# A change to a kernel

A Trainium2 kernel in raw Bass for eight cores. Each change is traced through the code before it is run; then its result is given, and at the end why.

## The reference

~~~python
import jax, jax.numpy as jnp
from jax import lax
import numpy as np
D_MODEL = 1024
BATCH = 8
SEQ = 2048
DEPTH = 1
DEC_BATCH = 128
DEC_SEQ = 1
PAST_LEN = 16384
PAGE_SIZE = 128
EXPAND = 2
D_MIX = EXPAND * D_MODEL
D_POOL = D_MIX // 2
D_RET = D_MIX - D_POOL
POOL_WINDOWS = (2, 4, 8, 16)
N_POOL_GROUPS = len(POOL_WINDOWS)
POOL_GROUP = D_POOL // N_POOL_GROUPS
POOL_BUF = max(POOL_WINDOWS) - 1
N_HEADS = 8
HEAD_DIM = D_RET // N_HEADS
D_IN_PROJ = 2 * D_POOL + 4 * D_RET
N_META = 16
CHUNK = 128
ROPE_BASE = 10000.0
EPS = 1e-6
kernel_name = "hymba_pool_retention_step"
def rms_norm(x, w):
    xf = x.astype(jnp.float32)
    y = xf * lax.rsqrt(jnp.mean(xf * xf, axis=-1, keepdims=True) + EPS)
    return (y * w.astype(jnp.float32)).astype(x.dtype)
def retention_log_decay():
    return jnp.log(1.0 - 2.0 ** (-5.0 - jnp.arange(N_HEADS, dtype=jnp.float32)))
def rotary(x, pos):
    half = HEAD_DIM // 2
    inv = ROPE_BASE ** (-jnp.arange(half, dtype=jnp.float32) / half)
    ang = pos.astype(jnp.float32)[:, None] * inv[None, :]
    cos, sin = jnp.cos(ang), jnp.sin(ang)
    x1, x2 = x[..., :half], x[..., half:]
    return jnp.concatenate([x1 * cos - x2 * sin, x1 * sin + x2 * cos], axis=-1)
def split_heads(t):
    b, L, _ = t.shape
    return t.reshape(b, L, N_HEADS, HEAD_DIM).transpose(0, 2, 1, 3)
def layer_inputs(h, norm_w, w_in, pos):
    hn = rms_norm(h, norm_w)
    proj = hn @ w_in
    o1 = D_POOL
    o2 = 2 * D_POOL
    o3 = o2 + D_RET
    o4 = o3 + D_RET
    o5 = o4 + D_RET
    u, gp, q, k, v, gr = jnp.split(proj, [o1, o2, o3, o4, o5], axis=-1)
    q = rotary(split_heads(q).astype(jnp.float32), pos)
    k = rotary(split_heads(k).astype(jnp.float32), pos) * (HEAD_DIM ** -0.5)
    v = split_heads(v).astype(jnp.float32)
    return u, gp, q, k, v, gr
def pool_mixer(u, buf, pos, w_grp, scale):
    b, L, _ = u.shape
    ext = jnp.concatenate([buf, u], axis=1).astype(jnp.float32)
    c = jnp.concatenate([jnp.zeros((b, 1, D_POOL), jnp.float32), jnp.cumsum(ext, axis=1)], axis=1)
    end = c[:, POOL_BUF + 1:]
    parts = []
    for g, w in enumerate(POOL_WINDOWS):
        sl = slice(g * POOL_GROUP, (g + 1) * POOL_GROUP)
        start = c[:, POOL_BUF + 1 - w: POOL_BUF + 1 - w + L, sl]
        cnt = jnp.minimum(pos + 1, w).astype(jnp.float32)[None, :, None]
        parts.append((end[..., sl] - start) / cnt)
    pooled = jnp.concatenate(parts, axis=-1) - u.astype(jnp.float32)
    pooled = pooled.reshape(b, L, N_POOL_GROUPS, POOL_GROUP)
    mixed = jnp.einsum("blgc,gcd->blgd", pooled, w_grp.astype(jnp.float32)).reshape(b, L, D_POOL)
    mixed = mixed * scale.astype(jnp.float32)
    return mixed.astype(u.dtype), ext[:, -POOL_BUF:].astype(u.dtype)
def retention_block(S, q, k, v, log_g):
    L = q.shape[2]
    idx = jnp.arange(L, dtype=jnp.float32)
    diff = idx[:, None] - idx[None, :]
    dmask = jnp.where(diff >= 0, jnp.exp(log_g[:, None, None] * jnp.maximum(diff, 0.0)), 0.0)
    scores = jnp.einsum("bhld,bhmd->bhlm", q, k) * dmask[None]
    inner = jnp.einsum("bhlm,bhmv->bhlv", scores, v)
    q_dec = q * jnp.exp(log_g[:, None] * (idx[None, :] + 1.0))[None, :, :, None]
    cross = jnp.einsum("bhld,bhdv->bhlv", q_dec, S)
    k_dec = k * jnp.exp(log_g[:, None] * (L - 1.0 - idx[None, :]))[None, :, :, None]
    S_new = jnp.exp(log_g * L)[None, :, None, None] * S + jnp.einsum("bhld,bhlv->bhdv", k_dec, v)
    return S_new, inner + cross
def retention_prompt(q, k, v, log_g):
    b, h, L, d = q.shape
    S0 = jnp.zeros((b, h, d, d), jnp.float32)
    S, o_meta = retention_block(S0, q[:, :, :N_META], k[:, :, :N_META], v[:, :, :N_META], log_g)
    n_chunks = (L - N_META) // CHUNK
    def to_chunks(t):
        return t[:, :, N_META:].reshape(b, h, n_chunks, CHUNK, d).transpose(2, 0, 1, 3, 4)
    def step(s, xs):
        return retention_block(s, xs[0], xs[1], xs[2], log_g)
    S, o_chunks = lax.scan(step, S, (to_chunks(q), to_chunks(k), to_chunks(v)))
    o_rest = o_chunks.transpose(1, 2, 0, 3, 4).reshape(b, h, n_chunks * CHUNK, d)
    return S, jnp.concatenate([o_meta, o_rest], axis=2)
def merge_branches(pool_o, gp, ret_o, gr, ret_norm_w, w_out):
    b, h, L, d = ret_o.shape
    rn = ret_o * lax.rsqrt(jnp.mean(ret_o * ret_o, axis=-1, keepdims=True) + EPS)
    rn = rn.transpose(0, 2, 1, 3).reshape(b, L, D_RET) * ret_norm_w.astype(jnp.float32)
    ret_y = (rn * jax.nn.silu(gr.astype(jnp.float32))).astype(pool_o.dtype)
    pool_y = pool_o * jax.nn.silu(gp)
    return jnp.concatenate([pool_y, ret_y], axis=-1) @ w_out
def setup_inputs(seed: int = 0) -> dict:
    key = jax.random.key(seed)
    ks = jax.random.split(key, 12)
    f32 = jnp.float32
    nrm = jax.random.normal
    return {
        "x_prompt": nrm(ks[0], (BATCH, SEQ, D_MODEL), f32),
        "x_sample": nrm(ks[1], (DEC_BATCH, DEC_SEQ, D_MODEL), f32),
        "state_ret": nrm(ks[2], (DEPTH, DEC_BATCH, N_HEADS, HEAD_DIM, HEAD_DIM), f32),
        "state_pool": nrm(ks[3], (DEPTH, DEC_BATCH, POOL_BUF, D_POOL), f32),
        "meta_tokens": nrm(ks[4], (N_META, D_MODEL), f32),
        "norm_w": 1.0 + 0.1 * nrm(ks[5], (DEPTH, D_MODEL), f32),
        "w_in": nrm(ks[6], (DEPTH, D_MODEL, D_IN_PROJ), f32) * D_MODEL ** -0.5,
        "w_pool": nrm(ks[7], (DEPTH, N_POOL_GROUPS, POOL_GROUP, POOL_GROUP), f32) * POOL_GROUP ** -0.5,
        "pool_scale": 1.0 + 0.1 * nrm(ks[8], (DEPTH, D_POOL), f32),
        "ret_norm_w": 1.0 + 0.1 * nrm(ks[9], (DEPTH, D_RET), f32),
        "w_out": nrm(ks[10], (DEPTH, D_MIX, D_MODEL), f32) * D_MIX ** -0.5,
        "final_norm_w": 1.0 + 0.1 * nrm(ks[11], (D_MODEL,), f32),
    }
def reference(x_prompt, x_sample, state_ret, state_pool, meta_tokens, norm_w, w_in, w_pool,
              pool_scale, ret_norm_w, w_out, final_norm_w):
    log_g = retention_log_decay()
    b_p = x_prompt.shape[0]
    meta = jnp.broadcast_to(meta_tokens.astype(x_prompt.dtype)[None], (b_p, N_META, D_MODEL))
    h_p = jnp.concatenate([meta, x_prompt], axis=1)
    pos_p = jnp.arange(h_p.shape[1], dtype=jnp.int32)
    h_s = x_sample
    pos_s = PAST_LEN + jnp.arange(x_sample.shape[1], dtype=jnp.int32)
    ret_p, ret_s, buf_p_list, buf_s_list = [], [], [], []
    for l in range(DEPTH):
        u, gp, q, k, v, gr = layer_inputs(h_p, norm_w[l], w_in[l], pos_p)
        buf0 = jnp.zeros((b_p, POOL_BUF, D_POOL), u.dtype)
        pool_o, buf_p = pool_mixer(u, buf0, pos_p, w_pool[l], pool_scale[l])
        S_p, ret_o = retention_prompt(q, k, v, log_g)
        h_p = h_p + merge_branches(pool_o, gp, ret_o, gr, ret_norm_w[l], w_out[l])
        u, gp, q, k, v, gr = layer_inputs(h_s, norm_w[l], w_in[l], pos_s)
        pool_o, buf_s = pool_mixer(u, state_pool[l].astype(u.dtype), pos_s, w_pool[l], pool_scale[l])
        S_s, ret_o = retention_block(state_ret[l].astype(jnp.float32), q, k, v, log_g)
        h_s = h_s + merge_branches(pool_o, gp, ret_o, gr, ret_norm_w[l], w_out[l])
        ret_p.append(S_p)
        ret_s.append(S_s)
        buf_p_list.append(buf_p)
        buf_s_list.append(buf_s)
    y_prompt = rms_norm(h_p, final_norm_w)[:, N_META:]
    y_sample = rms_norm(h_s, final_norm_w)
    ret_state_prompt = jnp.stack(ret_p, axis=0).astype(state_ret.dtype)
    ret_state_sample = jnp.stack(ret_s, axis=0).astype(state_ret.dtype)
    pool_buf_prompt = jnp.stack(buf_p_list, axis=0).astype(state_pool.dtype)
    pool_buf_sample = jnp.stack(buf_s_list, axis=0).astype(state_pool.dtype)
    return (y_prompt, y_sample, ret_state_prompt, ret_state_sample, pool_buf_prompt, pool_buf_sample)
~~~

## The kernel

This version passes the check below. Parts that the changes do not touch are left out, as marked.

~~~python
from contextlib import ExitStack
import numpy as np
import concourse.bass as bass
import concourse.mybir as mybir
from concourse.bass_utils import run_bass_kernel_spmd
F32 = mybir.dt.float32
BF16 = mybir.dt.bfloat16
ALU = mybir.AluOpType
AF = mybir.ActivationFunctionType
D = 1024
NH = 8
HD = 128
SEQ = 2048
NMETA = 16
NS = 16
PAST = 16384
EPS = 1e-6
NT = SEQ // 128
# ... lines 19 to 25 left out
class Task:
    def __init__(self, eng, fn, reads, writes, sem, cost, size, bias):
        self.eng, self.fn, self.reads, self.writes = eng, fn, list(reads), list(writes)
        self.sem, self.cost, self.size, self.bias = sem, cost, size, bias
        self.pre, self.suc = set(), set()
        self.queue, self.qsuc = None, []
class Prog:
# ... lines 33 to 43 left out
    def sb(self, name, shape, dt):
        return self.stack.enter_context(self.nc.sbuf_tensor(name, list(shape), dt))
    def ps(self, name, shape, dt):
        return self.stack.enter_context(self.nc.psum_tensor(name, list(shape), dt))
    def op(self, eng, fn, reads=(), writes=(), sem=None, cost=0.2, size=0, bias=0.0, queue=None, pad=0.0):
        t = Task(eng, fn, reads, writes, sem, cost, size, bias)
        t.pad = pad
        if queue is not None:
            t.queue = self.heads.get(queue)
            self.heads[queue] = t
        self.tasks.append(t)
        return t
# ... lines 56 to 199 left out
    def place(self, t):
        def name(b):
            return "b%d" % b.i if isinstance(b, Bank) else b
        eng, sem = t.eng, t.sem
        rds, wrs = [name(b) for b in t.reads], [name(b) for b in t.writes]
        semkey = sem or eng
# ... lines 206 to 216 left out
        if eng == "pool" and sem is None:
            add(("pool", self.cnt.get("pool", 0)))
        w = self.waited[eng]
        for k, v in deps.items():
            if w.get(k, 0) < v:
                self.streams[eng].append(("wait", k, v))
# ... lines 223 to 225 left out
        self.streams[eng].append(("ins", t.fn, semkey, inc))
# ... lines 227 to 232 left out
    def finish(self):
        for k, v in self.cnt.items():
            if self.waited["sp"].get(k, 0) < v:
                self.streams["sp"].append(("wait", k, v))
                self.waited["sp"][k] = v
    def emit(self):
# ... lines 239 to 262 left out
        def _(e):
            run(e, "sp")
HBM = 320e3
MARGIN = 0.4
SLACK = {"pe": 0.15, "act": 0.1, "dve": 0.1, "pool": 0.05, "sp": 0.05}
def c_pe(n, cols):
    return n * (max(cols / 2400.0, 0.025) + 0.0025)
def c_act(n, cols, ptr=0, acc=0):
    c = 0.186 + cols * 0.000833 + 0.093 * ptr + 0.21 * acc
    return c + (n - 1) * (c - 0.105)
def c_dve(n, cols, rate=1.0, ptr=0):
    c = 0.150 + cols / (960.0 * rate) + 0.06 * ptr
    return c + (n - 1) * (c - 0.075)
class Buf:
    def __init__(self, ap, k):
        self.ap = ap
        self.k = list(k)
TX = 4
NG = 4
WORD = (10, 11, 6, 7, 8, 9, 4, 5, 2, 3, 0, 1)
def build_program():
    nc = bass.Bass("TRN2", target_bir_lowering=False)
    def din(name, shape):
        return nc.dram_tensor(name, list(shape), F32, kind="ExternalInput").ap()
    def dout(name, shape):
        return nc.dram_tensor(name, list(shape), F32, kind="ExternalOutput").ap()
    x = din("x", [SEQ, D])
    meta = din("meta", [NMETA, D])
    xs = din("xs", [NS, D])
    S_in = din("S_in", [NH, HD, NS, HD])
    pool_in = din("pool_in", [NS * 15, D])
    w_in = din("w_in", [12, 128, 8 * 512])
    w_pool = din("w_pool", [4, 256, 256])
# ... lines 296 to 301 stand in the diff
    y = dout("y", [SEQ, D])
    ys = dout("ys", [NS, D])
    Sp = dout("Sp", [NH, HD, HD])
    Ss = dout("Ss", [NH, HD, NS, HD])
    pbp = dout("pbp", [15, D])
    pbs = dout("pbs", [NS, 15, D])
    P = Prog(nc)
    TM = 48
    w_in_bf = P.sb("w_in_bf", [128, 12, 8, 512], BF16)
# ... lines 311 to 313 left out
    normw = pack[:, 0:8]
# ... lines 315 to 318 left out
    band = pack[:, 176:496].bitcast(BF16)
# ... lines 320 to 322 left out
    xA_t = P.sb("xA", [128, D], F32)
    xr_t = P.sb("xr", [128, D], F32)
    F0_t = P.sb("F0", [128, D], F32)
    F1_t = P.sb("F1", [128, 512], F32)
    hn_t = P.sb("hn", [128, D], BF16)
    W0 = P.sb("W0", [128, D], BF16)
# ... lines 329 to 335 stand in the diff
    v_t = P.sb("v", [128, D], BF16)
    sgp_t = P.sb("sgp", [128, D], BF16)
    G_t = P.sb("G", [128, D], BF16)
    ry_t = P.sb("ry", [128, D], BF16)
    yT_t = P.sb("yT", [128, 2 * D], BF16)
    S_f32 = P.sb("S_f32", [128, D], F32)
    S_bf = P.sb("S_bf", [128, D], BF16)
# ... lines 343 to 349 stand in the diff
    sgrs = P.sb("sgrs", [128, 128], BF16)
    oT = P.sb("oT", [128, 128], F32)
    sm = P.sb("sm", [128, 32], F32)
    ss_x, rs_x, ss_r, rs_r = sm[:, 0:4], sm[:, 4:8], sm[:, 8:16], sm[:, 16:24]
    ss_f, rs_f, ss_s, rs_s = sm[:, 24:28], sm[:, 28:29], sm[:, 29:30], sm[:, 30:31]
# ... lines 355 to 360 left out
    def wo(i):
        return Buf(w_out_bf[:, i, :], ["wo%d" % i, "wo%db" % i])
    def wof(i):
        return Buf(w_out_bf[:, i, :].bitcast(F32), ["wo%d" % i, "wo%db" % i])
    def wof2(i):
        return Buf(w_out_bf[:, i:i + 2, :].rearrange("p a b -> p (a b)").bitcast(F32),
# ... lines 367 to 369 left out
    def sc(a, n):
        return Buf(scr[:, a * 512:(a + n) * 512], sck(a, n))
    def scy(a):
        return Buf(scr[:, a * 512:(a + 4) * 512], sck(a, 4))
    def scf(a, n):
        return Buf(scr[:, a * 512:(a + n) * 512].bitcast(F32), sck(a, n))
    xA = Buf(xA_t[:, :], ["xA", "xAs", "xAm", "xAh"])
    xr = Buf(xr_t[:, :], ["xr0", "xr1", "xr2", "xr3"])
    xrb = xr_t[:].bitcast(BF16)
    F0h = [Buf(F0_t[:, 0:512], ["f0a"]), Buf(F0_t[:, 512:1024], ["f0b"])]
    F1 = Buf(F1_t[:, :], ["f1"])
    Fsets = ([(F0h[0], F1), (wof(12), wof(13)), (wof(14), wof(15))], [(F0h[0], F1), (F0h[1], F1)], [(F0h[0], F1)])
    Fmode, fr = [0], [0]
    def nextF():
        fs = Fsets[Fmode[0]]
        fr[0] += 1
# ... lines 386 to 404 stand in the diff
    sgB = {}
    yTB = {}
    for t in range(1, NT + 1):
        if t <= 3:
            o = 4 * (t - 1)
            GB[t], kdB[t], vB[t] = wo(o), wo(o + 1), wo(o + 2)
            sgB[t] = wo(11 + t)
            yTB[t] = (Buf(yT_t[:, :], yTk), scy(0), scy(4))[t - 1]
        else:
            GB[t], vB[t] = Buf(G_t[:, :], ["GA", "GB"]), Buf(v_t[:, :], ["vA", "vB"])
            sgB[t] = Buf(sgp_t[:, :], ["sgA", "sgB"])
            kdB[t] = Buf(kd_t[:, :], ["kdA", "kdB"])
            yTB[t] = Buf(yT_t[:, :], yTk)
    csB = {t: Buf(csb[t % 4][:, :], ["cs%d" % (t % 4)]) for t in range(NT + 1)}
    csB[0] = Buf(xr_t[:, 768:896], ["xr3"])
# ... lines 420 to 423 left out
    def dma(eng, out, in_, reads, writes, nbytes, sem=None, bias=0.0, queue=None, pad=0.0):
        if sem is None:
            uniq[0] += 1
            sem = "d_u%d" % uniq[0]
        return P.op(eng, lambda e: e.dma_start(out=out, in_=in_), reads=reads, writes=writes, sem=sem,
                    cost=0.6 if eng == "pool" else 0.5, size=nbytes, bias=bias, queue=queue, pad=pad)
# ... lines 430 to 436 stand in the diff
        dma("pool", w_in_bf[:, blk, k0:k1, :].rearrange("p a b -> p (a b)"), w_in[blk, :, k0 * 512:k1 * 512], behind,
# ... lines 438 to 457 stand in the diff
                r = None
                for kc in range(a, a + 4):
                    w = w_out_bf[:, kc, :]
                    r = e.tensor_scalar(out=w, in0=w, scalar1=retwc[:, kc - 8:kc - 7], scalar2=None, op0=ALU.mult)
                return r
            P.op("dve", f, reads=["retwc"] + WOK[2 * a:2 * a + 8], writes=WOK[2 * a:2 * a + 8], cost=c_dve(4, D, 4))
    def rstd(ss, rs, c0, n, r0, r1, inv_n, ssk, rsk, i0=None, behind=()):
        i0 = r0 if i0 is None else i0
        P.op("dve", lambda e: e.tensor_scalar(out=rs[r0:r1, c0:c0 + n], in0=ss[i0:i0 + r1 - r0, c0:c0 + n], scalar1=inv_n,
                                              scalar2=EPS, op0=ALU.mult, op1=ALU.add), reads=[ssk] + list(behind), writes=[rsk],
# ... lines 468 to 471 left out
    def load_x(t, dst, queue=None, behind=()):
        dma("pool" if queue else "sp", dst.ap, x[(t - 1) * 128:t * 128, :], behind, dst.k, 1 << 19,
            None if queue or dst is not xA else "d_xA", queue=queue)
    def load_cs(t, queue=None, behind=()):
        T = tT(t)
        dma("pool" if queue else "sp", csB[t].ap[:T, :], c_cs[t, 0:T, :], behind, csB[t].k, 1 << 16,
            None if queue else "d_cs%d" % (t % 4), queue=queue)
    def A1(t, xb, hb):
        T = tT(t)
        c = t % 4
        P.op("act", lambda e: e.activation(out=hb.ap[:T, :], in_=xb.ap[:T, :], func=AF.Square,
# ... lines 483 to 488 stand in the diff
    def tr_mm(T, src, c0=0, c1=8):
        b = Bank()
        def tr(e):
            r = None
            for c in range(c0, c1):
# ... lines 494 to 498 left out
    def dtr(src, dst, dk, sem):
        P.op("sp", lambda e: e.dma_start_transpose(out=dst.rearrange("p (c t) -> p c t", c=8), in_=src.ap),
             reads=src.k, writes=dk, sem=sem, cost=0.6, size=1 << 19)
    def A2(t, hb):
        T = tT(t)
        d = hnT[t]
        if t > NG:
            dtr(hb, d.ap, d.k, "d_th%d" % (t % 2))
            return
        n = 5 if t == 1 else 8
        b = tr_mm(T, hb, 0, n)
        def ev(e):
            r = None
            for kc in range(n):
                r = e.tensor_scalar(out=d.ap[:, kc * T:(kc + 1) * T], in0=bkb(b)[:, kc * T:(kc + 1) * T],
                                    scalar1=normw[:, kc:kc + 1], scalar2=None, op0=ALU.mult)
            return r
        P.op("dve", ev, reads=[b, "normw"], writes=d.k[:1] if n < 8 else d.k, cost=c_dve(n, T))
        if n < 8:
            b2 = tr_mm(T, hb, n, 8)
            def ev2(e):
                r = None
                for kc in range(n, 8):
                    r = e.activation(out=d.ap[:, kc * T:(kc + 1) * T], in_=bkb(b2)[:, kc * T:(kc + 1) * T],
                                     func=AF.Copy, scale=normw[:, kc:kc + 1])
                return r
            P.op("act", ev2, reads=[b2, "normw"], writes=d.k[1:], cost=c_act(8 - n, T, ptr=1))
    def pj_mm(t, c0):
# ... lines 527 to 529 left out
        blk = c0 // 512
        for half in ((0, 1) if blk == WORD[0] and t <= NG else (None,)):
            def mm(e, half=half):
                r = None
                for kc in range(4 * (half or 0), 4 if half == 0 else 8):
                    r = e.matmul(bk(b)[:T, :], lhsT=h.ap[:, kc * T:(kc + 1) * T],
                                 rhs=w_in_bf[:, blk, kc, :], start=(kc == 0), stop=(kc == 7))
                return r
            P.op("pe", mm, reads=h.k + wk(blk, half) + ([b] if half else []), writes=[b],
                 cost=c_pe(8 if half is None else 4, 512))
        return b
    def gp_mm(t, fcs, blk0=2):
        T, w = tT(t), 128 if t else NS
# ... lines 543 to 545 left out
        def mm(e):
            r = None
            for i, fc in enumerate(fcs):
                for kc in range(8):
                    r = e.matmul(bk(b)[:, i * w:(i + 1) * w],
                                 lhsT=w_in_bf[:, blk0 + fc // 4, kc, fc % 4 * 128:(fc % 4 + 1) * 128],
                                 rhs=h.ap[:, kc * T:kc * T + w], start=(kc == 0), stop=(kc == 7))
# ... lines 553 to 555 left out
    def act_ev(dst, dk, src, sk, n, func=AF.Copy):
        P.op("act", lambda e: e.activation(out=dst() if callable(dst) else dst, in_=src(), func=func),
             reads=sk, writes=dk, cost=c_act(1, n))
    def rotary(t, which, hh):
# ... lines 560 to 577 left out
        sinb = cs.ap[:T, 64:128].unsqueeze(1).broadcast_to([T, 4, 64])
        def rot(e):
            e.scalar_tensor_tensor(out=f1[:, :, 0, :], in0=f0[:, :, 1, :], scalar=-1.0, in1=sinb,
                                   op0=ALU.mult, op1=ALU.mult)
            return e.tensor_tensor(out=f1[:, :, 1, :], in0=f0[:, :, 0, :], in1=sinb, op=ALU.mult)
        P.op("dve", rot, reads=Fa.k + cs.k, writes=Fb.k, cost=c_dve(2, 256))
        P.op("dve", lambda e: e.tensor_tensor(out=f0, in0=f0, in1=cosb, op=ALU.mult),
             reads=Fa.k + Fb.k + cs.k, writes=Fa.k, cost=c_dve(1, 512))
        P.op("dve", lambda e: e.tensor_tensor(out=dst, in0=Fa.ap[:T, :], in1=Fb.ap[:T, :], op=ALU.add),
             reads=Fa.k + Fb.k, writes=dk, cost=c_dve(1, 512))
    def p_u(t):
        T = tT(t)
        for hh in range(2):
            b = pj_mm(t, hh * 512)
            sl = slice(hh * 512, (hh + 1) * 512)
            if t in (0, NT):
                R = NS if t == 0 else 128
                Fa, _ = nextF()
                act_ev(Fa.ap[:R, :], Fa.k, lambda b=b: bk(b)[:R, :], [b], 512)
                if t == 0:
                    dma("sp", pbs[:, 14, sl], Fa.ap[0:NS, :], Fa.k, [], 1 << 15)
                else:
                    dma("sp", pbp[:, sl], Fa.ap[113:128, :], Fa.k, [], 1 << 15)
            act_ev(uB[t].ap[:T, sl], [uB[t].k[hh]], lambda b=b: bk(b)[:T, :], [b], 512)
    def p_gp(t):
        T = tT(t)
        for hh in range(2):
            b = gp_mm(t, range(4 * hh, 4 * hh + 4))
            if t:
                act_ev(sgB[t].ap[:, hh * 512:(hh + 1) * 512], [sgB[t].k[hh]], lambda b=b: bk(b), [b], 512, AF.Silu)
# ... lines 608 to 623 left out
    qTb = Buf(qT_t[:, :], ["qT"])
    kTb = Buf(kT_t[:, :], ["kT"])
    W0k = ["W0A", "W0B"]
    def tr_to(t, src, dst, sem):
        if t >= TX:
            dtr(src, dst.ap, dst.k, sem)
            return
        b = tr_mm(128, src)
        act_ev(dst.ap, dst.k, lambda: bkb(b), [b], D)
    def att_dS(t):
        kb, vb = kdB[t], vB[t]
        r0, r1 = (0, 128) if t else (32, 32 + NMETA)
        out = []
        for g in range(2):
# ... lines 638 to 640 left out
                for i in range(4):
                    h = 4 * g + i
                    r = e.matmul(bk(b)[:, i * 128:(i + 1) * 128], lhsT=kb.ap[r0:r1, h * 128:(h + 1) * 128],
                                 rhs=vb.ap[r0:r1, h * 128:(h + 1) * 128], start=True, stop=True)
                return r
            P.op("pe", mm, reads=[kb.k[g], vb.k[g]], writes=[b], cost=c_pe(4, 128))
# ... lines 647 to 653 stand in the diff
            def mm(e, b=b, g=g):
                r = None
                for i in range(4):
                    h = 4 * g + i
                    r = e.matmul(bk(b)[:, i * 128:(i + 1) * 128], lhsT=kTb.ap[:, h * 128:(h + 1) * 128],
                                 rhs=qTb.ap[:, h * 128:(h + 1) * 128], start=True, stop=True)
                return r
            P.op("pe", mm, reads=qTb.k + kTb.k, writes=[b], cost=c_pe(4, 128))
            def ev(e, b=b, g=g):
                r = None
                for i in range(4):
                    h = 4 * g + i
                    r = e.scalar_tensor_tensor(out=W0[:, h * 128:(h + 1) * 128], in0=bk(b)[:, i * 128:(i + 1) * 128],
                                               scalar=float(GAM[h] ** -128.0), in1=mask[:, :],
                                               op0=ALU.mult, op1=ALU.mult)
                return r
            P.op("dve", ev, reads=[b, "mask"], writes=["W0" + tag], cost=c_dve(4, 128))
        rb = []
        vb, gb = vB[t], GB[t]
        for g, tag in ((0, "A"), (1, "B")):
            b = Bank()
            def mm(e, b=b, g=g):
                r = None
                for i in range(4):
                    h = 4 * g + i
                    o = bk(b)[:, i * 128:(i + 1) * 128]
                    e.matmul(o, lhsT=W0[:, h * 128:(h + 1) * 128], rhs=vb.ap[:, h * 128:(h + 1) * 128],
                             start=True, stop=False)
                    r = e.matmul(o, lhsT=qTb.ap[:, h * 128:(h + 1) * 128], rhs=S_bf[:, h * 128:(h + 1) * 128],
                                 start=False, stop=True)
                return r
            P.op("pe", mm, reads=["W0" + tag, "S_bf" + tag, vb.k[g]] + qTb.k, writes=[b], cost=c_pe(8, 128))
            rb.append(b)
        for g, b in enumerate(att_dS(t)):
            tag = "AB"[g]
            def upd(e, b=b, g=g):
                r = None
                for i in range(4):
                    h = 4 * g + i
                    r = e.scalar_tensor_tensor(out=S_f32[:, h * 128:(h + 1) * 128], in0=S_f32[:, h * 128:(h + 1) * 128],
                                               scalar=float(GAM[h] ** 128.0), in1=bk(b)[:, i * 128:(i + 1) * 128],
                                               op0=ALU.mult, op1=ALU.add)
                return r
            P.op("dve", upd, reads=[b, "S_f32" + tag], writes=["S_f32" + tag], cost=c_dve(4, 128))
            if t < NT:
                s_copy(g)
        for g, tag in ((0, "A"), (1, "B")):
# ... lines 701 to 710 left out
            def gate(e, b=b, g=g):
                r = None
                for i in range(4):
                    h = 4 * g + i
                    r = e.scalar_tensor_tensor(out=ry_t[:, h * 128:(h + 1) * 128], in0=bk(b)[:, i * 128:(i + 1) * 128],
                                               scalar=rs_r[:, h:h + 1], in1=gb.ap[:, h * 128:(h + 1) * 128],
                                               op0=ALU.mult, op1=ALU.mult)
                return r
            P.op("dve", gate, reads=[b, "rs_r" + tag, gb.k[g]], writes=["ry" + tag], cost=c_dve(4, 128, ptr=1))
        if t == NT:
            dma("sp", Sp.rearrange("h d v -> d h v"), S_f32[:].rearrange("p (h v) -> p h v", h=8),
                ["S_f32A", "S_f32B"], [], 1 << 19)
        yb = yTB[t]
        if TX <= t < NT:
            dtr(ryb, yb.ap[:, D:2 * D], yb.k[4:], "d_ty")
        else:
            b = tr_mm(128, ryb)
            act_ev(yb.ap[:, D:2 * D], yb.k[4:], lambda b=b: bkb(b), [b], D)
    def s_copy(g):
        tag = "AB"[g]
        P.op("dve", lambda e: e.tensor_copy(out=S_bf[:, g * 512:(g + 1) * 512], in_=S_f32[:, g * 512:(g + 1) * 512]),
             reads=["S_f32" + tag], writes=["S_bf" + tag], cost=c_dve(1, 512, 2))
# ... lines 733 to 738 stand in the diff
            def mm(e, b=b, hh=hh):
                r = None
                for jj in range(4):
                    j = 4 * hh + jj
                    g = j // 2
# ... lines 744 to 750 stand in the diff
                 reads=[b], writes=[pl.k[hh]], cost=c_dve(1, 512))
        for hh in range(2):
            b = Bank()
            def mm2(e, b=b, hh=hh):
                r = None
                for gg in range(2):
                    g = 2 * hh + gg
                    for dd in range(2):
                        o = (gg * 2 + dd) * 128
                        for cc in range(2):
                            wc = (g * 2 + cc) * 256 + dd * 128
# ... lines 762 to 767 left out
            P.op("dve", lambda e, b=b, sl=sl: e.tensor_tensor(out=yb.ap[:, sl], in0=bk(b), in1=sg.ap[:, sl], op=ALU.mult),
                 reads=[b, sg.k[hh]], writes=yb.k[2 * hh:2 * hh + 2], cost=c_dve(1, 512))
    def outp(t):
        T = 128 if t else NS
        yap, yk = (yTB[t].ap, yTB[t].k) if t else (None, None)
        xb = xr if 0 < t < NT else xA if t else Buf(F0_t[:, :], ["f0a", "f0a", "f0b", "f0b"])
        xk = xb.k
        sem = "d_xr%d" % (t if t in (0, NT) else 1)
        if t:
            dma("sp", xb.ap, x[(t - 1) * 128:t * 128, :], [], xb.k, 1 << 19, sem)
        else:
            dma("sp", xb.ap[:T, :], xs[:, :], [], xb.k, 1 << 16, sem)
        fin = t == NT
        if not t:
            b = Bank()
            def mmT(e, b=b):
                r = None
                for dc in range(8):
                    for kc in range(16):
                        r = e.matmul(bk(b)[:, dc * NS:(dc + 1) * NS], lhsT=w_out_bf[:, kc, dc * 128:(dc + 1) * 128],
                                     rhs=yTs[:, kc * NS:(kc + 1) * NS], start=(kc == 0), stop=(kc == 15))
                return r
            P.op("pe", mmT, reads=["yTs0", "yTs1"] + WOK, writes=[b], cost=c_pe(128, NS))
            r1, r2 = sc67.ap[:, 0:128], sc67.ap[:, 128:256]
            parts = [sc7[:, i * 128:(i + 1) * 128] for i in range(3)]
            for i, (src, nxt) in enumerate(((lambda b=b: bk(b)[:, 0:128], r1), (lambda: r1, r2), (lambda: r2, None))):
                P.op("dve", lambda e, i=i, src=src: e.tensor_copy(out=parts[i], in_=src()),
                     reads=[b, "sc6", "sc6h"][0 if i == 0 else 1:], writes=["sc7", "sc7h"], cost=c_dve(1, 128))
                if nxt is not None:
                    P.op("dve", lambda e, i=i, src=src, nxt=nxt: e.tensor_tensor(out=nxt, in0=src(), in1=parts[i], op=ALU.subtract),
                         reads=[b, "sc7", "sc6"][0 if i == 0 else 1:], writes=["sc6", "sc6h"], cost=c_dve(1, 128))
        chunks = [(0, 512), (512, 256), (768, 256)] if fin else [(0, 512), (512, 512)]
        z = scf(0, 4)
        for n, (c0, w) in enumerate(chunks):
# ... lines 802 to 805 left out
            if not t:
                def mmB(e, b=b, n=n):
                    r = None
                    for dc in range(4 * n, 4 * n + 4):
                        for i in range(3):
                            r = e.matmul(bk(b)[:NS, (dc % 4) * 128:(dc % 4 + 1) * 128],
                                         lhsT=parts[i][:, dc * NS:(dc + 1) * NS], rhs=ident[:, :], start=(i == 0), stop=(i == 2))
                    return r
                P.op("pe", mmB, reads=["sc7", "sc7h", "ident"] + hk, writes=[b], cost=c_pe(12, 128))
            for half in range(2 if t else 0):
                def mm(e, b=b, sl=sl, w=w, half=half):
                    r = None
                    for kc in range(8 * half, 8 * half + 8):
                        r = e.matmul(bk(b)[:T, 0:w], lhsT=yap[:, kc * 128:kc * 128 + T],
# ... lines 820 to 854 left out
        for i, eng in enumerate(("sp", "act")):
            sl = slice(512 * i, 512 * i + 512)
            dma(eng, y[(NT - 1) * 128:, sl], z.ap[:, sl], z.k[4 * i:4 * i + 4], [], 1 << 18, "d_y%d" % i)
    def s_load(s):
        h, qd = s // 4, s % 4
# ... lines 860 to 864 left out
    def s_step(s):
        h, qd = s // 4, s % 4
        if qd == 0:
# ... lines 868 to 870 left out
        sb = Sinb[s % 3]
        P.op("pool", lambda e: e.tensor_tensor(
            out=Rh.ap[0:NS, :].rearrange("p (s v) -> p s v", s=4),
            in0=vM_t[0:NS, h * 128:(h + 1) * 128].unsqueeze(1).broadcast_to([NS, 4, 128]),
            in1=ident[0:NS, 4 * qd:4 * qd + 4].unsqueeze(2).broadcast_to([NS, 4, 128]),
            op=ALU.mult), reads=["vMA", "vMB", "ident"], writes=Rh.k, cost=1.1)
        b = Bank()
        P.op("pe", lambda e: e.matmul(bk(b), lhsT=kdM_t[0:NS, h * 128:(h + 1) * 128], rhs=Rh.ap[0:NS, :],
                                      start=True, stop=True), reads=kdB[0].k + Rh.k + sb.k, writes=[b], cost=0.3)
        P.op("dve", lambda e: e.scalar_tensor_tensor(
            out=sb.ap, in0=sb.ap, scalar=float(GAM[h]), in1=bk(b), op0=ALU.mult, op1=ALU.add),
            reads=sb.k + [b], writes=sb.k, cost=c_dve(1, 512))
        dma("sp", Ss[h, :, 4 * qd:4 * qd + 4, :], sb.ap.rearrange("p (s v) -> p s v", s=4), sb.k, [], 1 << 18,
            "d_ss%d" % (s % 3))
        act_ev(Sbf.ap, Sbf.k, lambda: sb.ap, sb.k, 512)
        def mm(e):
            r = None
            for sl in range(4):
                c = 4 * qd + sl
                r = e.matmul(bk(bo)[:, c:c + 1], lhsT=Sbf.ap[:, sl * 128:(sl + 1) * 128],
                             rhs=qTs[:, h * NS + c:h * NS + c + 1], start=True, stop=True)
            return r
        P.op("pe", mm, reads=["qTs"] + Sbf.k + ([bo] if qd else []), writes=[bo], cost=0.12)
        if qd == 3:
            P.op("dve", lambda e: e.tensor_copy(out=oT[:, h * NS:(h + 1) * NS], in_=bk(bo)[:, 0:NS]), reads=[bo],
                 writes=["oT%d" % h], cost=0.17)
    def s_ret():
# ... lines 898 to 904 left out
        P.op("dve", lambda e: e.tensor_scalar(out=rs_s[:, :], in0=bk(b)[:, 0:1], scalar1=1.0 / HD, scalar2=EPS,
                                              op0=ALU.mult, op1=ALU.add), reads=[b], writes=["rs_s"], cost=0.17)
        P.op("pool", lambda e: e.tensor_tensor(out=rs_s[:, :], in0=rs_s[:, :], in1=nh[:, 0:1], op=ALU.pow),
             reads=["rs_s", "nh"], writes=["rs_s"], cost=0.58)
        P.op("dve", lambda e: e.tensor_scalar(out=dg, in0=ident[:, :], scalar1=rs_s[:, 0:1], scalar2=None, op0=ALU.mult),
             reads=["rs_s", "ident"], writes=["sc7", "sc7h"], cost=c_dve(1, 128, ptr=1))
# ... lines 911 to 913 left out
        P.op("dve", lambda e: e.tensor_tensor(out=oT[:, :], in0=oT[:, :], in1=bk(b2)[:, 0:128], op=ALU.mult),
             reads=ok + [b2], writes=ok, cost=c_dve(1, 128))
        P.op("dve", lambda e: e.tensor_tensor(out=yTs[:, 128:256], in0=oT[:, :], in1=sgrs[:, :], op=ALU.mult),
             reads=ok + ["sgrs0", "sgrs1"], writes=["yTs1"], cost=c_dve(1, 128))
    spb, sel, pls = sc(0, 4), sc(4, 1), sc(5, 1)
    def s_pool():
        dma("pool", spb.ap[:120, :].rearrange("p (a d) -> p a d", a=2),
            pool_in.rearrange("(a r) d -> r a d", a=2)[:, :, :], [], spb.k, 1 << 20)
        dma("pool", sel.ap[:, 0:192], c_csel[:, :], [], sel.k, 1 << 17)
        dma("sp", pbs[:, 0:14, :], pool_in.rearrange("(s j) d -> s j d", j=15)[:, 1:15, :], spb.k, [], 1 << 20)
        cselv = sel.ap[:, 0:128].rearrange("p (a g s) -> p a g s", a=2, g=4)
        cuv = sel.ap[:, 128:192].rearrange("p (g s) -> p g s", g=4)
        b = Bank()
        def mm1(e):
            r = None
            for j in range(8):
                g = j // 2
                o = bk(b)[:, j * NS:(j + 1) * NS]
# ... lines 932 to 938 stand in the diff
             cost=c_dve(1, 128))
        b2 = Bank()
        def mm2(e):
            r = None
            for i2 in range(8):
                g, dd = i2 // 2, i2 % 2
                for cc in range(2):
                    o = (g * 2 + cc) * 256 + dd * 128
                    r = e.matmul(bk(b2)[:, i2 * NS:(i2 + 1) * NS], lhsT=w_pool_bf[:, o:o + 128],
                                 rhs=pls.ap[:, (2 * g + cc) * NS:(2 * g + cc + 1) * NS], start=(cc == 0), stop=(cc == 1))
            return r
        P.op("pe", mm2, reads=pls.k + ["w_pool_bf"], writes=[b2], cost=0.6)
        P.op("dve", lambda e: e.tensor_tensor(out=yTs[:, 0:128], in0=bk(b2)[:, 0:128], in1=sgps[:, :], op=ALU.mult),
             reads=[b2, "sgps0", "sgps1"], writes=["yTs0"], cost=c_dve(1, 128))
# ... lines 953 to 959 stand in the diff
    dma("sp", pack[:], c_pack[:, :], [], ["ident", "mask", "band", "dec", "normw", "retwc"], 1 << 18, queue="i")
# ... lines 961 to 967 stand in the diff
    load_w(WORD[0], 1)
    load_cs(1, "w")
    load_cs(0, "w")
    load_x(3, stage[3], "w")
    for i, t in enumerate(order0):
        if t == 0:
            load_w(WORD[1], None, ["rs_x1"])
            load_cs(2, "w", ["rs_x2"])
        if t == 3:
            load_x(4, stage[4], "w", ["rs_x0"])
            load_w(WORD[2])
        A1(t, stage.get(t, xA), hbufs[i])
        A2(t, hbufs[i])
    load_cs(3, "w")
    load_w(WORD[3])
    load_cs(4, "w")
    for i in range(4, 10):
        load_w(WORD[i])
        if i == 5:
            dma("pool", yT_t[:].bitcast(F32), pool_scale[0:1, :].broadcast_to([128, D]), [], yTk, 1 << 19, queue="w")
            dma("pool", scr[:, :].bitcast(F32).rearrange("p (g cc d) -> p g cc d", g=4, cc=2),
                w_pool.rearrange("g (cc p) d -> p g cc d", p=128), [], sc(0, 8).k, 1 << 20, queue="w")
# ... lines 990 to 995 stand in the diff
        in0=scr[:, :].bitcast(F32).rearrange("p (g cc d) -> p g cc d", g=4, cc=2),
        in1=yT_t[:].bitcast(F32).rearrange("p (g d) -> p g d", g=4).unsqueeze(2).broadcast_to([128, 4, 2, 256]),
        op=ALU.mult), reads=sc(0, 8).k + yTk, writes=["w_pool_bf"], cost=2.3)
    for t in order0:
        p_gr(t)
# ... lines 1001 to 1005 left out
    for g, b in enumerate(att_dS(0)):
        P.op("dve", lambda e, b=b, g=g: e.tensor_copy(out=S_f32[:, g * 512:(g + 1) * 512], in_=bk(b)),
             reads=[b], writes=["S_f32" + "AB"[g]], cost=c_dve(1, 512))
# ... lines 1009 to 1014 left out
    bq = tr_mm(TM, qdb)
    P.op("act", lambda e: e.activation(
        out=qTs[:, :].rearrange("p (h s) -> p h s", h=8),
        in_=bkb(bq)[:, 0:8 * TM].rearrange("p (h s) -> p h s", h=8)[:, :, 0:NS], func=AF.Copy),
        reads=[bq], writes=["qTs"], cost=0.3)
    for t in (2, 3):
        for hh in range(2):
            rotary(t, "q", hh)
# ... lines 1023 to 1028 stand in the diff
    Fmode[0] = 2
    for t in order0:
        p_gp(t)
    p_u(0)
    for t in (1, 2, 3):
        p_u(t)
        pool(t)
# ... lines 1036 to 1043 stand in the diff
        A1(t, xA, hnb)
        if t + 1 <= NT:
            load_x(t + 1, xA)
        A2(t, hnb)
    def proj(t):
# ... lines 1049 to 1054 stand in the diff
        p_gr(t)
        p_gp(t)
    head(5)
    for t in (1, 2, 3):
        outp(t)
    for t in range(4, NT + 1):
# ... lines 1061 to 1079 left out
def _constants():
    c = {}
    c["c_ident"] = np.eye(128, dtype=np.float32)
    half = HD // 2
    inv = 10000.0 ** (-np.arange(half, dtype=np.float64) / half)
    pos = np.zeros((NT + 1, 128), np.float64)
    pos[0, 0:NS] = PAST
    pos[0, 32:32 + NMETA] = np.arange(NMETA)
    for t in range(1, NT + 1):
        pos[t] = NMETA + (t - 1) * 128 + np.arange(128)
    ang = (pos.astype(np.float32)[:, :, None] * inv.astype(np.float32)[None, None, :]).astype(np.float32).astype(np.float64)
    cs = np.zeros((NT + 1, 128, 128), np.float32)
    cs[:, :, 0:64] = np.cos(ang)
    cs[:, :, 64:128] = np.sin(ang)
    c["c_cs"] = cs
    g = np.array(GAM, np.float64)
    l = np.arange(128, dtype=np.float64)[:, None]
    sc = HD ** -0.5
    dec = np.zeros((128, 4, 8), np.float64)
# ... lines 1099 to 1102 left out
    dec[32:32 + NMETA, 3, :] = g[None, :] ** (15.0 - l[:NMETA]) * sc
    c["c_dec"] = dec.reshape(128, 32).astype(np.float32)
    mi = np.arange(128)
    c["c_mask"] = (mi[None, :] >= mi[:, None]).astype(np.float32)
    band = np.zeros((128, 640), np.float32)
    tp = np.arange(128)[:, None]
    t = np.arange(128)[None, :]
    for gi, w in enumerate(WINS):
        d = t - tp
        band[:, gi * 128:(gi + 1) * 128] = ((d >= 0) & (d <= w - 1)) / w - (d == 0)
# ... lines 1113 to 1119 stand in the diff
        for a in range(2):
            for r in range(120):
                s, j = a * 8 + r // 15, r % 15
# ... lines 1123 to 1129 stand in the diff
    c["c_pack"] = np.concatenate([c.pop("c_dec"), bits(c.pop("c_ident")), bits(c.pop("c_mask")), bits(band)], 1)
    c["c_csel"] = np.concatenate([csel.reshape(128, -1), cu.reshape(128, -1)], 1)
    return c
_CACHE = {}
def kernel(x_prompt, x_sample, state_ret, state_pool, meta_tokens, norm_w, w_in, w_pool,
           pool_scale, ret_norm_w, w_out, final_norm_w):
    f = lambda a: np.ascontiguousarray(np.asarray(a, dtype=np.float32))
# ... lines 1137 to 1142 left out
    shared = {
        "meta": f(meta_tokens),
        "w_in": f(np.asarray(w_in)[0].reshape(8, 128, 12, 512).transpose(2, 1, 0, 3).reshape(12, 128, 4096)),
        "w_pool": f(np.asarray(w_pool)[0]),
        "pool_scale": f(np.asarray(pool_scale).reshape(1, D)),
        "w_out": f(np.asarray(w_out)[0].reshape(4, 4, 128, D).transpose(0, 2, 1, 3).reshape(4, 128, 4 * D)),
# ... lines 1149 to 1154 stand in the diff
    for c in range(8):
        m = dict(shared)
        m["x"] = x_prompt[c]
        m["xs"] = f(x_sample[c * NS:(c + 1) * NS, 0, :])
        m["S_in"] = f(state_ret[0, c * NS:(c + 1) * NS].transpose(1, 2, 0, 3))
        m["pool_in"] = f(state_pool[0, c * NS:(c + 1) * NS].reshape(NS * 15, D))
# ... lines 1161 to 1163 left out
    y_prompt = np.stack([R[c]["y"] for c in range(8)], 0).astype(np.float32)
    y_sample = np.concatenate([R[c]["ys"] for c in range(8)], 0).reshape(8 * NS, 1, D).astype(np.float32)
    ret_p = np.stack([R[c]["Sp"] for c in range(8)], 0)[None].astype(np.float32)
    ret_s = np.concatenate([np.asarray(R[c]["Ss"]).transpose(2, 0, 1, 3) for c in range(8)], 0)[None].astype(np.float32)
    pb_p = np.stack([R[c]["pbp"] for c in range(8)], 0)[None].astype(np.float32)
    pb_s = np.concatenate([R[c]["pbs"] for c in range(8)], 0)[None].astype(np.float32)
    return (y_prompt, y_sample, ret_p, ret_s, pb_p, pb_s)
~~~

## The check

Each version is built for the chip and then run in the instruction-level simulator with its race detector on. The run must end, and the outputs must be finite and agree with the reference within bounds. A version can fail by a data race, a semaphore race, a deadlock, NaN or inf, wrong values, a read of memory that it has not written, or a refusal by the build. The simulator fills memory that was never written with NaN and refuses most reads of bytes that still belong to an earlier tile.

## Change 1, to the kernel above

~~~diff
--- before.py
+++ after.py
@@ -296,6 +296,7 @@
     pool_scale = din("pool_scale", [1, D])
     w_out = din("w_out", [4, 128, 4 * D])
     finw = din("finw", [1, D])
+    norm_row = din("norm_row", [1, D])
     c_pack = din("c_pack", [128, 496])
     c_cs = din("c_cs", [NT + 1, 128, 128])
     c_csel = din("c_csel", [128, 192])
@@ -329,7 +330,7 @@
     pl_t = W0
     hnT_t = P.sb("hnTs", [128, 2 * D], BF16)
     u_t = P.sb("us", [128, 2 * D], BF16)
-    qd_t = P.sb("qd", [128, D], BF16)
+    normw_b = P.sb("normw_b", [128, D], F32)
     kd_t = P.sb("kd", [128, D], BF16)
     qT_t = P.sb("qT", [128, D], BF16)
     kT_t = P.sb("kT", [128, D], BF16)
@@ -343,7 +344,6 @@
     scr = P.sb("scr", [128, 4 * D], BF16)
     vM_t = P.sb("vM", [128, D], BF16)
     kdM_t = P.sb("kdM", [128, D], BF16)
-    uM_t = P.sb("uM", [128, D], BF16)
     qTs = P.sb("qTs", [128, 128], BF16)
     sgps = P.sb("sgps", [128, 128], BF16)
     yTs = P.sb("yTs", [128, 256], BF16)
@@ -386,19 +386,19 @@
         return fs[fr[0] % len(fs)]
     WOK = ["wo%d%s" % (i, z) for i in range(16) for z in ("", "b")]
     yTk = ["yT%d" % i for i in range(8)]
-    hnb = Buf(hn_t[:, :], ["hn"])
+    hnb = Buf(hn_t[:, :], ["qdA", "qdB"])
     ryb = Buf(ry_t[:, :], ["ryA", "ryB"])
     hnT = {0: Buf(xrb[:, 1024:1024 + 8 * TM], ["xr2"]), 3: Buf(xrb[:, 0:1024], ["xr0", "xr1"]),
            1: Buf(hnT_t[:, 0:D], ["hnT0", "hnT0a"]), 2: Buf(hnT_t[:, D:2 * D], ["hnT1"])}
     hnT[4] = Buf(F0_t[:, 512:1024].bitcast(BF16), ["f0b"])
     for t in range(5, NT + 1):
         hnT[t] = Buf(hnT_t[:, (t % 2) * D:(t % 2 + 1) * D], [["hnT0", "hnT0a"], ["hnT1"]][t % 2])
-    uB = {0: Buf(uM_t[:, :], ["uMA", "uMB"])}
+    uB = {0: Buf(kdM_t[64:64 + TM, :], ["uMA", "uMB"])}
     plB = {}
     for t in range(1, NT + 1):
         uB[t] = Buf(u_t[:, (t % 2) * D:(t % 2 + 1) * D], ["u%dA" % (t % 2), "u%dB" % (t % 2)])
         plB[t] = wo(15) if t <= 3 else Buf(pl_t[:, :], ["W0A", "W0B"])
-    qdb = Buf(qd_t[:, :], ["qdA", "qdB"])
+    qdb = hnb
     kdB = {0: Buf(kdM_t[:, :], ["kdMA", "kdMB"])}
     vB = {0: Buf(vM_t[:, :], ["vMA", "vMB"])}
     GB = {}
@@ -430,7 +430,7 @@
     def tT(t):
         return 128 if t else TM
     def wk(blk, half=None):
-        a, b = ["win%d" % blk, "win%dd" % blk], ["win%de" % blk, "win%da" % blk]
+        a, b = ["win%d" % blk], ["win%de" % blk]
         return a + b if half is None else b if half else a
     def load_w(blk, half=None, behind=()):
         k0, k1 = (0, 8) if half is None else (4 * half, 4 * half + 4)
@@ -438,20 +438,6 @@
             wk(blk, half), (k1 - k0) << 18, queue="w")
     def load_w_out(b):
         dma("pool", w_out_bf[:, b * 4:(b + 1) * 4, :].rearrange("p a b -> p (a b)"), w_out[b], [], ["wo%d%s" % (i, z) for i in range(4 * b, 4 * b + 4) for z in ("", "b")], 1 << 21, queue="w")
-    def fold_w(blk):
-        for eng, k0, n in (("dve", 0, 2), ("dve", 2, 2), ("act", 4, 1), ("act", 5, 1), ("act", 6, 1), ("act", 7, 1)):
-            def f(e, eng=eng, k0=k0, n=n):
-                r = None
-                for kc in range(k0, k0 + n):
-                    w = w_in_bf[:, blk, kc, :]
-                    s = normw[:, kc:kc + 1]
-                    if eng == "act":
-                        r = e.activation(out=w, in_=w, func=AF.Copy, scale=s)
-                    else:
-                        r = e.tensor_scalar(out=w, in0=w, scalar1=s, scalar2=None, op0=ALU.mult)
-                return r
-            P.op(eng, f, reads=["normw", "win%d%s" % (blk, "e" if k0 >= 4 else "")], writes=["win%d%s" % (blk, eng[0])],
-                 cost=0.28 * n if eng == "dve" else 0.7)
     def fold_w_out():
         for a in (8, 12):
             def f(e, a=a):
@@ -483,6 +469,11 @@
                                            accum_out=ss_x[:T, c:c + 1]), reads=xb.k + (["ss_x1"] if t == 2 else []), writes=hb.k + ["ss_x%d" % c],
              cost=c_act(1, D, acc=1))
         rstd(ss_x, rs_x, c, 1, 0, T, 1.0 / D, "ss_x%d" % c, "rs_x%d" % c, None, () if t else hnT[1].k[:1])
+        if t > NG:
+            P.op("dve", lambda e: e.scalar_tensor_tensor(out=hb.ap, in0=xb.ap, scalar=rs_x[:, c:c + 1], in1=normw_b[:, :],
+                                                         op0=ALU.mult, op1=ALU.mult),
+                 reads=xb.k + ["rs_x%d" % c, "normw_b"], writes=hb.k, cost=c_dve(1, D, ptr=1))
+            return
         P.op("dve", lambda e: e.tensor_scalar(out=hb.ap[:T, :], in0=xb.ap[:T, :], scalar1=rs_x[:T, c:c + 1],
                                               scalar2=None, op0=ALU.mult), reads=xb.k + ["rs_x%d" % c], writes=hb.k,
              cost=0.76)
@@ -647,7 +638,8 @@
             out.append(b)
         return out
     def att(t):
-        tr_to(t, qdb, qTb, "d_tq")
+        if t < TX:
+            tr_to(t, qdb, qTb, "d_tq")
         tr_to(t, kdB[t], kTb, "d_tk")
         for g, tag in ((0, "A"), (1, "B")):
             b = Bank()
@@ -733,6 +725,7 @@
     def pool(t):
         ucur, upr = uB[t], uB[t - 1]
         po = 576 if t == 1 else 512
+        bpr = band[64:64 + TM, :] if t == 1 else band
         yb, sg, pl = yTB[t], sgB[t], plB[t]
         for hh in range(2):
             b = Bank()
@@ -744,7 +737,7 @@
                     e.matmul(bk(b)[:, jj * 128:(jj + 1) * 128], lhsT=ucur.ap[:, j * 128:(j + 1) * 128],
                              rhs=band[:, g * 128:(g + 1) * 128], start=True, stop=False)
                     r = e.matmul(bk(b)[:, jj * 128:jj * 128 + 16], lhsT=upr.ap[:, j * 128:(j + 1) * 128],
-                                 rhs=band[:, po + g * 16:po + (g + 1) * 16], start=False, stop=True)
+                                 rhs=bpr[:, po + g * 16:po + (g + 1) * 16], start=False, stop=True)
                 return r
             P.op("pe", mm, reads=[ucur.k[hh], upr.k[hh], "band"], writes=[b], cost=c_pe(4, 128) + c_pe(4, 16))
             P.op("dve", lambda e, b=b, hh=hh: e.tensor_copy(out=pl.ap[:, hh * 512:(hh + 1) * 512], in_=bk(b)),
@@ -932,7 +925,7 @@
                 e.matmul(o, lhsT=spb.ap[:120, j * 128:(j + 1) * 128], rhs=cselv[:120, 0, g, :], start=True, stop=False)
                 e.matmul(o, lhsT=spb.ap[:120, 1024 + j * 128:1024 + (j + 1) * 128], rhs=cselv[:120, 1, g, :],
                          start=False, stop=False)
-                r = e.matmul(o, lhsT=uM_t[0:NS, j * 128:(j + 1) * 128], rhs=cuv[:NS, g, :], start=False, stop=True)
+                r = e.matmul(o, lhsT=kdM_t[64:64 + NS, j * 128:(j + 1) * 128], rhs=cuv[64:64 + NS, g, :], start=False, stop=True)
             return r
         P.op("pe", mm1, reads=spb.k + sel.k + uB[0].k, writes=[b], cost=1.0)
         P.op("dve", lambda e: e.tensor_copy(out=pls.ap[:, 0:128], in_=bk(b)[:, 0:128]), reads=[b], writes=pls.k,
@@ -953,7 +946,6 @@
     stage = {0: xA, 1: wof2(2), 2: wof2(6), 3: wof2(10), 4: Buf(yT_t[:].bitcast(F32), yTk)}
     P.op("dve", lambda e: e.memset(xA_t[0:TM, :], 0.0), writes=xA.k, cost=1.2)
     P.op("dve", lambda e: e.memset(nh[:], -0.5), writes=["nh"])
-    P.op("dve", lambda e: e.memset(uM_t[:, :], 0.0), writes=uB[0].k, cost=1.2)
     P.op("act", lambda e: e.activation(out=ss_s[:, :], in_=nh[:, 0:1], func=AF.Square), reads=["nh"], writes=["ss_s"],
          cost=1.5, bias=1e5)
     load_x(1, stage[1])
@@ -961,7 +953,7 @@
     P.heads["i"] = P.tasks[-1]
     dma("sp", xA_t[0:NS, :], xs[:, :], [], ["xAs"], 1 << 16)
     dma("sp", xA_t[32:32 + NMETA, :], meta[:, :], [], ["xAm"], 1 << 16)
-    hbufs = [hnb, ryb, qdb, Buf(W0[:, :], W0k), sgB[4]]
+    hbufs = [hnb, ryb, Buf(kd_t[:, :], ["kdA", "kdB"]), Buf(W0[:, :], W0k), sgB[4]]
     order0 = (1, 2, 0, 3, 4)
     load_x(2, stage[2], "w")
     load_w(WORD[0], 0)
@@ -990,6 +982,7 @@
     load_x(5, xA, "w")
     load_w(WORD[10])
     load_w(WORD[11])
+    dma("sp", normw_b[:], norm_row[0:1, :].broadcast_to([128, D]), ["win%d" % WORD[8]], ["normw_b"], 1 << 19, queue="late")
     dma("sp", finw_b[:], finw[0:1, :].broadcast_to([128, D]), ["win1"], ["finw_b"], 1 << 19, queue="late")
     P.op("dve", lambda e: e.tensor_tensor(
         out=w_pool_bf[:].rearrange("p (g cc d) -> p g cc d", g=4, cc=2),
@@ -1023,6 +1016,7 @@
         att(t)
     for hh in range(2):
         rotary(4, "q", hh)
+    tr_to(4, qdb, qTb, "d_tq")
     load_w_out(0)
     load_w_out(1)
     load_w_out(2)
@@ -1036,8 +1030,6 @@
     p_u(4)
     Fmode[0] = 1
     load_w_out(3)
-    for blk in WORD:
-        fold_w(blk)
     fold_w_out()
     def head(t):
         load_cs(t)
@@ -1049,6 +1041,7 @@
         p_u(t)
         for hh in range(2):
             rotary(t, "q", hh)
+        tr_to(t, qdb, qTb, "d_tq")
         for hh in range(2):
             rotary(t, "k", hh)
         p_v(t)
@@ -1113,7 +1106,7 @@
         d2 = t + 128 - tp
         band[:, 512 + gi * 16:512 + (gi + 1) * 16] = ((d2 <= w - 1) / w)[:, 0:16]
         d3 = t + NMETA - tp[:NMETA]
-        band[32:32 + NMETA, 576 + gi * 16:576 + (gi + 1) * 16] = ((d3 <= w - 1) / w)[:, 0:16]
+        band[96:96 + NMETA, 576 + gi * 16:576 + (gi + 1) * 16] = ((d3 <= w - 1) / w)[:, 0:16]
     csel = np.zeros((128, 2, 4, 16), np.float32)
     cu = np.zeros((128, 4, 16), np.float32)
     for gi, w in enumerate(WINS):
@@ -1123,7 +1116,7 @@
                 if j >= 15 - (w - 1):
                     csel[r, a, gi, s] = 1.0 / w
         for s in range(16):
-            cu[s, gi, s] = 1.0 / w - 1.0
+            cu[64 + s, gi, s] = 1.0 / w - 1.0
     def bits(a):
         u = np.ascontiguousarray(a).view(np.uint32) >> 16
         return (u[:, 0::2] | (u[:, 1::2] << 16)).astype(np.uint32).view(np.float32)
@@ -1149,6 +1142,7 @@
         "finw": f(np.asarray(final_norm_w).reshape(1, D)),
     }
     shared.update(consts)
+    shared["norm_row"] = f(np.asarray(norm_w, np.float32).reshape(1, D))
     shared["c_pack"] = f(np.concatenate([np.asarray(norm_w, np.float32).reshape(8, 128).T,
                                          np.asarray(ret_norm_w, np.float32).reshape(8, 128).T, consts["c_pack"]], 1))
     in_maps = []
~~~

### Trace

1. Diff in order.
- New DRAM input `norm_row` [1, D].
- `qd_t` (bf16, 2 KiB per partition) goes; `normw_b` (F32, 4 KiB) arrives.
- `uM_t` (2 KiB) goes.
- `hnb` takes keys qdA/qdB; `uB[0]` becomes `kdM_t[64:112]`; `qdb = hnb`.
- `wk` drops the "d" and "a" keys; `fold_w` and its calls go.
- `A1` for t > 4 multiplies by `normw_b`.
- `att` transposes q only for t < TX; `tr_to(4, ...)` follows `rotary(4, "q")`, and `proj` transposes q after its rotary.
- `pool(1)` uses `band[64:112]`; `mm1` of `s_pool` uses partitions 64:80 of `kdM_t` and `cuv`.
- The `uM_t` memset goes; `hbufs[2]` becomes `kd_t`.
- A DMA fills `normw_b` on queue "late".
- The constants move from band rows 32:48 to 96:112, and from cu rows s to 64+s.

2. Space: minus 2048, minus 2048, plus 4096 bytes per partition gives zero. The total is that of the version that passes.

3. Who writes `normw_b` before its first read? `dma("sp", normw_b[:], norm_row[0:1, :].broadcast_to([128, D]), ["win%d" % WORD[8]], ["normw_b"], ...)`. WORD[8] is 2, so the read key is `win2`, which `load_w(2)` writes, since `wk(2)` = [win2, win2e]. The first reader is `A1(5)` in `head(5)`, later in program order, with "normw_b" among its reads. The host adds `shared["norm_row"]` with shape (1, 1024). On queue "late" this DMA leads and finw (behind win1) follows. Neither of their producers depends on `A1(5)`, so no cycle appears.

4. Operands of the new `scalar_tensor_tensor`: in0 is `xA` f32, in1 is `normw_b` f32, both in SBUF at partition 0; the scalar is rs_x[:, c:c+1] in fp32; the output is hn_t in bf16. The Trainium skill warns of a Vector hang when two SBUF inputs start in different quadrants; both start in quadrant 0 here. The preceding Square writes `hb.k`, so the write after it is tracked. `load_x(t+1, xA)` follows and meets the `xb.k` reads. These accesses are all named.

5. Is the norm weight applied exactly once?
- Tiles 0 to 4: `A2` applies `normw[:, kc:kc+1]` after the PE transpose (ev, and ev2 for t = 1).
- Tiles 5 to 16: `A1` multiplies along the free axis by normw_b, then `dtr` transposes with no scale.
- Weights stay raw, with `fold_w` gone.
In the old code folding came after `p_u(4)`, the last projection of tile 4, so early tiles always used raw weights. Each tile gets one factor. Middle tile 9: hn = x*rs*normw, hnT slot 1, raw weights: correct. Rounding moves from the weight to the activation, of the same bf16 size.

6. `wk` keys. `load_w(10, 0)` writes win10, `load_w(10, 1)` writes win10e; other blocks write both. `pj_mm` reads `wk(blk, half)`: half 0 gives win10, half 1 win10e, None both. The keys dropped were the folds' destinations. The reads line of `gp_mm` is left out.

7. Can `hnb = qdb` lose q? In the prologue `A1(1)` and `A2(1)` use hn_t under qdA/qdB; the PE transpose reads `src`, and rotary q writes later under the same names. Tile 0 moves to kd_t, whose keys kdA/kdB match `kdB[4]`; `kdB[1..3]` are wo buffers. So rotary k of tile 4 waits for tile 0's transpose. Tile 4: rotary writes qdA and qdB, `tr_to(4, qdb, qTb, "d_tq")` takes the `dtr` path as 4 >= TX, and only afterwards does `head(5)` write hn_t. The write after read carries the d_tq completion, since `dtr` reads `src.k`. Without the moved transpose, `head(5)` would have destroyed q4 before `att(4)`; the moved line prevents that.

8. Can the early transpose overwrite qTb too soon? `att(2)` and `att(3)` come before `tr_to(4)` and read qTb under "qT". The loop at 1061 is left out, but the old code bounds it: `att(t)` read qdb, and `rotary(t+1, "q")` overwrote qdb, so a passing version must have `att(t)` before `proj(t+1)`. Hence `tr_to(5)` in `proj(5)` follows `att(4)`, and its write of qT waits for att(4)'s PE reads. Tile 10 and tile 16 behave alike. Each head consumes its hn inside `A2`, and each proj consumes its q before anything else; whichever order the loop gives them, the two uses cannot interleave in program order. `att(4)` skips its q transpose, so qTb is not rewritten from a stale hn.

9. DMA transposes: the Trainium skill warns that transposes in flight from two descriptor streams corrupt each other. `dtr` always issues from "sp", the added ones included, so there is one stream. d_tq has one increment per tile; the next is ordered behind readers that waited for the previous one.

10. `uB[0]` on kdM rows 64:112. `p_u(0)` writes `uB[t].ap[:T, sl]`, T = 48, from PSUM partitions 0:48 to SBUF 64:112; both start on quadrant boundaries and the count fits below 128. The k of tile 0 uses rows 0:48, `att_dS(0)` reads rows 32:48, `s_step` reads rows 0:16. No bytes are shared, so separate names uMA and kdMA are sound in the printed lines. Whether an unprinted line touches all of kdM_t cannot be seen.

11. Unwritten memory after the memset's removal? `pool(1)` now reads `upr.ap`, 48 rows, all written by `p_u(0)`. Rows 80:96 derive from xA rows 16:32, zeroed by `memset(xA_t[0:TM, :], 0.0)`. `mm1` reads 64:80, within the written span. sel is loaded on all 128 partitions, columns 0:192, so cuv[64:80] is written. For t = 2, upr is `uB[1]` with 128 rows and band is full height.

12. Values. Meta token i sits at row 32+i of tile 0, so partition 96+i; the band constant is at 96:112, columns 576:640, matching po = 576. Rows 64:96 of those columns are zero. Sample s is at partition 64+s, as is cu[64+s]. Contractions match: 48 against 48, and 16 against 16, both operands starting at 64.

13. PE row tiles. `pool(1)` mixes K = 128 with K = 48 at row 64 in one bank; `mm1` mixes K = 120 with K = 16 at row 64. Starts of 64 match a legal row position. The Trainium skill measures a collision for different row tiles of one tiling mode; here the partial ones all start at row 64, the same row tile, and the full-height ones are in another tiling mode. The skill does not measure this mixed-mode pair, so a small doubt stays. Accumulation is start=True then start=False on the same columns, unchanged.

14. Other uses of the renamed buffer: a left-out line (802 to 854) that touches hn_t under "hn" would lose its ordering. No printed line does; `hk` is defined out of sight. That stays open.

15. Forecast: no fault follows from the printed lines. The riskiest access is hn_t serving both the head and q; `tr_to(t, qdb, qTb, "d_tq")` right after rotary q, reading qdA/qdB, closes it. Next comes kdM rows 64:112, closed by the 48-row `upr` and the moved constants. A pass is expected.

Verdict before the run: it passes the check (chance of passing: 86 in 100).

### Result

The version passed the check.

## Why change 1 passed

A near version gave wrong values:

~~~text
output 0 (8, 2048, 1024): relative error 4.342e-01 (under 2e-2 is asked for); farthest at (6, 1644, 956): 2.223670482635498 for -1.2175437211990356
output 1 (128, 1, 1024): relative error 2.856e-03 (under 2e-2 is asked for); farthest at (71, 0, 1021): 0.13268890976905823 for 0.11726606637239456
output 2 (1, 8, 8, 128, 128): relative error 3.654e-03 (under 2e-2 is asked for); farthest at (0, 4, 7, 124, 66): -10.67562484741211 for -10.752278327941895
output 3 (1, 128, 8, 128, 128): relative error 4.221e-04 (under 2e-2 is asked for); farthest at (0, 30, 0, 21, 98): -0.2471855878829956 for -0.25640320777893066
[cut]
~~~

From that version to this one:

~~~diff
--- before.py
+++ after.py
@@ -639,5 +639,6 @@
         return out
     def att(t):
-        tr_to(t, qdb, qTb, "d_tq")
+        if t < TX:
+            tr_to(t, qdb, qTb, "d_tq")
         tr_to(t, kdB[t], kTb, "d_tk")
         for g, tag in ((0, "A"), (1, "B")):
@@ -1016,4 +1017,5 @@
     for hh in range(2):
         rotary(4, "q", hh)
+    tr_to(4, qdb, qTb, "d_tq")
     load_w_out(0)
     load_w_out(1)
@@ -1040,4 +1042,5 @@
         for hh in range(2):
             rotary(t, "q", hh)
+        tr_to(t, qdb, qTb, "d_tq")
         for hh in range(2):
             rotary(t, "k", hh)
~~~

The most exposed place is `hn_t`, which now holds both the normalised input (`hnb`) and the rotated q (`qdb = hnb`). In program order `rotary(4, "q", hh)` fills it, and `head(5)` then reaches `A1(t, xA, hnb)`, which overwrites it before `att(4)` in the later loop. `tr_to(4, qdb, qTb, "d_tq")` stands between them, and `proj` has the same call after its q rotary. `att` skips its own copy through `if t < TX:`, so scores and the `S_bf` product read q from `qTb`. The shared keys qdA and qdB order the overwrite after that read.

The near version transposed inside `att(t)`, after the next head. Every access was ordered, but the bytes were hn, so the result was wrong values and no race. Its message fits: output 0 is off by 4.342e-01, farthest at row 1644, which is tile 13. The printed retention states, 3.654e-03 and 4.221e-04, and y_sample, 2.856e-03, stay within 2e-2: the prompt state update uses k and v only, and tile 0's q was taken earlier. The message names no instruction; the three differing places fix the cause. The rule comes from the code: matching names order accesses but do not keep a value alive past its next writer in program order.

The trace in hindsight. The forecast was right, and step 7 decided it: it placed `head(5)` between the q rotary and `att(4)` and named the moved transpose as what prevents the loss. Step 8 inferred the order of `att(t)` before `proj(t+1)` from a left-out loop, reasoning from the old code. Steps 6, 10 and 14 left open the reads of `gp_mm`, other uses of `kdM_t` and the key "hn"; the pass settles these for the simulator. Step 13's doubt about mixing a full-height matmul with one at row 64 in one bank is not settled for the chip; that is not run.

To carry over. When two values are merged into one buffer under shared keys, list its writers and readers in program order, and check that each value is consumed before the next writer, because the dependency tracking orders the overwrite without preserving the data.
